# A change to a kernel

A Trainium2 kernel in raw Bass. Each change is traced through the code before it is run; then its result is given, and at the end why.

## The inputs

From the reference program:

~~~python
D_MODEL = 1024
BATCH = 1
SEQ = 128
DEPTH = 1
DEC_BATCH = 1
DEC_SEQ = 512
PAST_LEN = 128
GRID_W = 64
EPS = 1e-6
POOL_WIDTH = 256
POOL_GROUPS = 4
POOL_WINDOWS = (2, 4, 8, 16)
HYENA_WIDTH = 256
HYENA_BANDS = 16
HYENA_EMB = 1 + 2 * HYENA_BANDS
HYENA_FFN = 64
SCONV_WIDTH = 256
NA_HEADS = 8
NA_HEAD_DIM = 64
NA_WIDTH = NA_HEADS * NA_HEAD_DIM
NA_ROWS = 8
NA_COLS = 16
QBLK_COLS = 16
KBLK_COLS = 32
CTX_QBLK = 128
N_BRANCH = 4
IN_WIDTH = POOL_WIDTH + 3 * HYENA_WIDTH + 3 * SCONV_WIDTH + 3 * NA_WIDTH
MOE_GROUPS = 4
MOE_EXPERTS_PER_GROUP = 8
MOE_TOP_K = 2
MOE_D_FF = 256
kernel_name = 'hybrid_dit_step'
~~~

The reference program's inputs, by name, type and shape:

~~~text
x_prompt: float32 [1, 128, 1024]
x_sample: float32 [1, 512, 1024]
cache_k: float32 [1, 1, 128, 8, 64]
cache_v: float32 [1, 1, 128, 8, 64]
c: float32 [1, 1024]
c_ctx: float32 [1024]
w_ada: float32 [1, 1024, 6144]
b_ada: float32 [1, 6144]
norm_mix: float32 [1, 1024]
w_in: float32 [1, 1024, 3328]
w_gate: float32 [1, 1024, 4096]
b_gate: float32 [1, 4096]
pool_w: float32 [1, 4, 64, 64]
pool_scale: float32 [1, 256]
hyena_conv: float32 [1, 3, 768]
hyena_f1: float32 [1, 33, 64]
hyena_fb1: float32 [1, 64]
hyena_f2: float32 [1, 64, 64]
hyena_fb2: float32 [1, 64]
hyena_f3: float32 [1, 64, 256]
hyena_freq: float32 [1, 64]
hyena_decay: float32 [1, 256]
hyena_bias: float32 [1, 256]
sconv_w: float32 [1, 3, 256]
na_rpb: float32 [1, 8, 15, 31]
w_br_a: float32 [1, 256, 1024]
w_br_b: float32 [1, 256, 1024]
w_br_c: float32 [1, 256, 1024]
w_br_d: float32 [1, 512, 1024]
w_out: float32 [1, 1024, 1024]
norm_ffn: float32 [1, 1024]
w_route_group: float32 [1, 1024, 4]
b_route_group: float32 [1, 4]
w_route_exp: float32 [1, 4, 1024, 8]
b_route_exp: float32 [1, 4, 8]
w_e_gate: float32 [1, 4, 8, 1024, 256]
w_e_up: float32 [1, 4, 8, 1024, 256]
w_e_down: float32 [1, 4, 8, 256, 1024]
norm_final: float32 [1024]
~~~

## The kernel

This version passes the check below. Parts that the changes do not touch are left out, as marked.

~~~python
from contextlib import ExitStack
import numpy as np
import concourse.bass as bass
from concourse import mybir
F32 = mybir.dt.float32
U32 = mybir.dt.uint32
I32 = mybir.dt.int32
ALU = mybir.AluOpType
ACT = mybir.ActivationFunctionType
AX = mybir.AxisListType
P = 128
D = 1024
KD = D // P
TC, TL = 128, 512
T = TC + TL
NT = T // P
# ... lines 17 to 19 left out
EXPERTS = NG * NE
# ... lines 21 to 23 left out
PAD = 8
CPAD = PAD
# ... lines 26 to 31 stand in the diff
PIECES = [(0, 8), (8, 16), (24, 16), (40, 16), (56, 8)]
KEY0, KEYS = (0, 64, 192, 320), (192, 256, 256, 192)
# ... lines 34 to 37 left out
CAP = 64
HD2 = D // 2
BLOCKS = -(-T // CAP)
LIST = BLOCKS * CAP
NPAIR = 2 * T
# ... lines 43 to 49 stand in the diff
RANKS = list(range(EARLY))
for _i in range(PAIRED // 2):
    RANKS += [LONE + 2 * _i, LONE + 2 * _i + 1]
    RANKS += [(_double if _double and _n < 2 else _single).pop(0) for _n in range(min(EVERY - 2, len(_double) + len(_single)))]
# ... lines 54 to 64 left out
W0 = 384
# ... lines 66 to 74 left out
def pair(t):
    return [("p", t), ("pm", t), ("pn", t), ("p", t + 1)]
def layout(items):
    at, out = 0, {}
# ... lines 79 to 89 left out
def constants():
    f = np.float32
    blob = np.zeros((P, CB["_"][1]), f)
    def put(name, v):
        blob[:v.shape[0], CB[name][0]:CB[name][1]] = v
    i = np.arange(P)
# ... lines 96 to 102 stand in the diff
    put("slot0", np.tile(np.arange(EXPERTS) * float(LIST), (P, 1)))
    put("pair", np.stack([s * T + t * P + i for s in range(2) for t in range(NT)], 1))
# ... lines 105 to 130 left out
    def odd_dft(L):
        n = 3 * L // 2
        a = 2 * np.pi * ((2 * np.arange(n // 2)[None, :] + 1) * np.arange(n)[:, None] % (2 * n)) / (2 * n)
        fwd = np.concatenate([np.cos(a[:L]), -np.sin(a[:L])], 1)
# ... lines 135 to 146 stand in the diff
        w = f(2.0 * np.pi / L) * t
# ... lines 148 to 154 stand in the diff
        first = np.clip(q - 8, 0, GRID_W - 16)
        k = np.concatenate([np.tile(at + np.arange(n), GR) for at, n in pieces])[None, :]
        return np.where((k >= first) & (k < first + 16), 0.0, NEG)
    win = np.concatenate([window(1, PIECES[1:3]), window(0, PIECES[0:2]), window(3, PIECES[3:5])], 1).astype(f)
    return {"blob": blob, "dft": dft, "z": z, "lists": lists, "win": win}
HALVES = {n: (4 + i // 2, i % 2) for i, n in enumerate([0, 1, 2, 3, 4, 5, 6, 7, 8, 10, 12, 14, 16, 18, 21, 22])}
def make_steps():
# ... lines 162 to 169 stand in the diff
    for b in range(len(BRANCHES)):
        for dj in range(KD):
# ... lines 172 to 204 left out
    for t in range(NT):
# ... lines 206 to 208 left out
        if t:
            s += [("route", t - 1)]
        s += [("ob", t), ("ha", t)]
        if t:
            s += [("pos", t - 1)]
# ... lines 214 to 220 stand in the diff
assert len(AT) == len(STEPS)
def loads_of(step):
# ... lines 223 to 229 left out
    if k == "gate":
        n = step[1] * KD + step[2]
        early = [("ada",) + HALVES[n]] if n in HALVES else []
        return early + [("gate", step[1], step[2] // 2)]
    if k in ("gp", "gm", "gn", "gq"):
        n = step[1]
        early = [("ada",) + HALVES[i] for i in (n, n + 1) if i in HALVES] if k == "gp" else []
# ... lines 237 to 264 left out
def build(nc, I, O):
    with ExitStack() as ctx:
        def sb(name, n, parts=P, dt=F32):
            return ctx.enter_context(nc.sbuf_tensor(name, [parts, n], dt))
        def sem(name):
            return ctx.enter_context(nc.semaphore(name))
# ... lines 271 to 278 left out
        nrm = small[:, 33:37]
# ... lines 280 to 282 left out
        RY = sb("mixer_region", 6 * T)
        RQ = sb("qkv_region", 12 * T)
        RP = sb("padded_region", 8 * WPAD)
        RD = sb("dft_region", 8 * NBL + 2 * NBC + 6 * TL + 2 * TC)
        RB = sb("bias_region", 1792)
        RH = sb("hyena_region", 8800)
# ... lines 289 to 295 left out
        yT = RY[:, :].rearrange("p (j t) -> p j t", t=T)
# ... lines 297 to 303 left out
        zt = RQ[0:33, NT * D:NT * D + T]
        f1s = RQ[0:33, NT * D + T:NT * D + T + 64]
        f2s = RQ[0:64, NT * D + T + 64:NT * D + T + 128]
        f3s = RQ[0:64, NT * D + T + 128:NT * D + T + 384]
# ... lines 308 to 314 stand in the diff
            return adr[c % 2]
        ROW_OF = {5: 0, 2: 1, 4: 2, 3: 3}
# ... lines 317 to 333 stand in the diff
        sn = RH[0:64, 6144:6144 + 4 * T].rearrange("p (i t) -> p i t", i=4)
        bias = [RB[:, TAB * h:TAB * (h + 1)] if h < 2 else RH[:, TAB * (h - 2):TAB * (h - 1)] for h in range(HEADS)]
        hb = 6 * TAB
        raw = [RQ[:, 256 * h:256 * (h + 1)] if h < 2 else RH[:, hb + 1536 + 256 * (h % 2):hb + 1792 + 256 * (h % 2)]
# ... lines 338 to 386 left out
        idsel = RB[:, 128:448].rearrange("p (n e) -> p n e", e=EXPERTS)
        ranked = RB[:, 448:608].rearrange("p (t e) -> p t e", e=EXPERTS)
        early = RB[0:EXPERTS, 1640:1640 + 2 * CAP]
        ssq_first, ssq_part = small[:, 55:60], small[:, 60:65]
        idxT = RB[0:EXPERTS, 1056:1568]
        idx_pair = RB[:, 608:608 + PAIRED // 2]
        perm = RB[0:EXPERTS, 736:768]
# ... lines 394 to 397 left out
        atplace = RP[:, 2944:2944 + 2 * NT * 2 * CAP].rearrange("p (n j) -> p n j", j=2 * CAP)
# ... lines 399 to 410 left out
        ROWCOLS = 2 * EXPERTS + PAIRED // 2
        wsize, wprompt = take(ROWCOLS + 1), take(ROWCOLS + 1)
# ... lines 413 to 455 left out
        pair_ps = [ctx.enter_context(nc.psum_tensor(f"pair{i}", [P, 1024], F32)) for i in range(4)]
# ... lines 457 to 464 left out
        psum_full = [sem(f"psum_full{i}") for i in range(4)]
        psum_free = [sem(f"psum_free{i}") for i in range(4)]
        ring_full = [sem(f"ring_full{i}") for i in range(RING + HELD)]
        blob_in, vecs_in, x_in, filt_in, dft_in, cache_in, bias01_in, pw_in, route_in, nfin_in = (
            sem(n) for n in ("blob_in", "vecs_in", "x_in", "filt_in", "dft_in", "cache_in", "bias01_in",
                             "pw_in", "route_in", "nfin_in"))
        shift_ready, shift_done = sem("router_shift_products"), sem("router_shift_done")
        raw_out = [sem(f"mod_sums_out{h}") for h in range(2)]
        raw_in, brows_in, rows_made = sem("mod_sums_in"), sem("row_biases_in"), sem("mod_rows_made")
        rows_out, rows_in, list_init, list_out, places_done, perm_done = (
            sem(n) for n in ("rows_out", "rows_in", "list_init", "list_out", "places_done", "perm_done"))
        rpb_out, cond_in, ada_summed = sem("rpb_out"), sem("cond_in"), sem("modulation_summed")
        win_in, val_out, val_in = sem("window_in"), sem("values_out"), sem("values_in")
        h2_out = [sem(f"h2_out{i}") for i in range(2)]
        bias_in = [sem(f"bias_in{i}") for i in range(2)]
        x_again, kv_out, y_out = sem("x_again"), sem("kv_out"), sem("y_out")
        dve_own, act_own, pool_own = sem("dve_own"), sem("act_own"), sem("pool_own")
        (vec_done, scT_done, ssq_done, rms_done, xn_done, mod1_done, modulated, ident_in, rows_cleared, sin_in, sin_out, env_done, filt_done,
         abs_done, conv_done, u_done, hs_done, ysp_done, ya_pooled, yb_done, yc_done, padded_read, bias_ready01,
         bias_ready, exp_in, exp_out, merged_add, orow_done, mod_done, x1_done, ssq2_done, rms2_done,
         h2a_done, h2_done, gexp_in, gexp_out, mask_done, slots_done, flags_done, sel_done, list_ready) = (
            sem(n) for n in ("vec_done", "scT_done", "ssq_done", "rms_done", "xn_done", "mod1_done", "modulated", "ident_in", "rows_cleared", "sin_in",
# ... lines 487 to 491 left out
        def ps(step):
            return pair_ps[AT[step] % 4]
        def computed(eng, step):
            eng.wait_ge(psum_full[AT[step] % 4], AT[step] // 4 + 1)
        def drained(eng, step):
            eng.wait_ge(psum_free[AT[step] % 4], AT[step] // 4 + 1)
        def frees(ins, step):
            ins.then_inc(psum_free[AT[step] % 4], 1)
# ... lines 500 to 503 left out
        class Own:
            def __init__(self, eng, s):
                self.eng, self.s, self.n = eng, s, 0
            def put(self, ins):
                self.n += 1
                ins.then_inc(self.s, 1)
            def wait(self):
                self.eng.wait_ge(self.s, self.n)
            def link(self, ins):
                self.put(ins)
                self.wait()
# ... lines 515 to 523 left out
        USES = [len(range(u, NBLK, BUFS)) for u in range(BUFS)]
        xg = [RY[:, HD2 * i:HD2 * (i + 1)] for i in range(BUFS)]
        sil, hid, hidT = ([RY[:, 2 * D + P * (2 * n + i):2 * D + P * (2 * n + i + 1)] for i in range(2)]
                          for n in range(3))
        xgT = [RP[:, 2 * D + HD2 * i:2 * D + HD2 * (i + 1)].rearrange("p (k h b) -> p k h b", k=4, h=2)
               for i in range(2)]
        yg = [RP[:, 3 * D + HD2 * i:3 * D + HD2 * (i + 1)] for i in range(BUFS)]
        w_full = [sem(f"expert_weights{i}") for i in range(SETS)]
        wd_full = [sem(f"expert_second_weights{i}") for i in range(SETS)]
        xg_full = [sem(f"gathered{i}") for i in range(BUFS)]
        y_sent = [sem(f"scattered{i}") for i in range(BUFS)]
        xT_full, xT_free, gu_full, gu_free, dn_full, dn_free, sil_done, ht_full, ht_free, ids_ready = (
            sem(n) for n in ("moe_x_turned", "moe_x_drained", "moe_up_full", "moe_up_free", "moe_down_full",
                             "moe_down_free", "moe_silu_done", "moe_hidden_turned", "moe_hidden_drained",
                             "expert_ids_ready"))
        scatters_done, pool_steps = sem("scatters_done"), sem("pool_steps")
        input_sums, weight_sums, product_kept = (
            sem(n) for n in ("input_sums", "weight_sums", "product_kept"))
        x_rest = sem("x_again_latent")
        g_input_sums, g_weight_sums, g_kept, gate_mixed, gate_ready = (
            sem(n) for n in ("gate_input_sums", "gate_weight_sums", "gate_product_kept", "gates_mixed", "gates_ready"))
        flags_counted, further_turned = sem("further_counted"), sem("further_listed")
        FC_PS, FL_PS = pair_ps[2][:, 2 * P:3 * P], pair_ps[2][:, HD2 + 2 * P:HD2 + 3 * P]
        ov_idx_in, ov_idx_ready = sem("further_idx_in"), sem("further_idx_ready")
        ov_w = sem("further_weights")
        MX, MG, MH, MD = ([pair_ps[n][:, HD2 * i:HD2 * (i + 1)] for i in range(2)] for n in range(4))
# ... lines 550 to 557 stand in the diff
            eng.wait_ge(list_ready, 1)
            return eng.value_load(ovi[0:1, 2 * NOV:2 * NOV + 1].bitcast(I32), min_val=0, max_val=NOV)
        @block.sync
        def _(sp):
# ... lines 562 to 622 left out
            before = None
            for pos in range(SETS, EXPERTS):
                e = expert_at(pos)
                sp.wait_ge(gu_full, END[pos - SETS] + 1)
                load_up(e, pos % SETS, w_full[pos % SETS])
                if pos > SETS:
                    sp.wait_ge(dn_full, END[pos - 1 - SETS] + 1)
                    load_down(before, (pos - 1) % SETS, wd_full[(pos - 1) % SETS])
                before = e
# ... lines 632 to 653 left out
        def _(pool):
            own = Own(pool, pool_own)
# ... lines 656 to 677 left out
            for g in range(4):
                a = 64 * (g % 2)
# ... lines 680 to 686 stand in the diff
                                          [[RPB_C, HEADS * RPB_R], [-1, QC], [1, 2 * QC]])).then_inc(rpb_out, 16)
            for t in range(NT):
# ... lines 689 to 849 left out
        def _(act):
            own = Own(act, act_own)
# ... lines 852 to 1023 left out
            def turned(n, u):
# ... lines 1025 to 1027 left out
                act.activation(xgT[u].rearrange("p k h b -> p (k h b)"), MX[u], ACT.Copy).then_inc(xT_free, 1)
# ... lines 1029 to 1049 left out
        def _(dve):
            own = Own(dve, dve_own)
            link, put = own.link, own.put
            ts, tt, stt = dve.tensor_scalar, dve.tensor_tensor, dve.scalar_tensor_tensor
            dve.memset(RB[:, 0:32 * KD], 0.0).then_inc(rows_cleared, 1)
            put(dve.memset(RP[:, :], 0.0))
            def normalise():
                dve.wait_ge(rms_done, 1)
                link(dve.reciprocal(rstd, rms))
                for t in range(NT):
                    ts(xrow[:, t, :], xrow[:, t, :], rstd[:, t:t + 1], None, ALU.mult).then_inc(xn_done, 1)
# ... lines 1061 to 1068 left out
            def sine_argument(n, st):
# ... lines 1070 to 1085 left out
                ts(x, x, lim, -lim, ALU.min, ALU.max).then_inc(sin_in, 1)
            def hyena_convs(c):
# ... lines 1088 to 1094 left out
                conv3(cvt[:, 1, :], pt[:, SLOT[6 + c], :], taps(4 + c)).then_inc(conv_done, 1)
                dve.wait_ge(conv_done, 3 * c + 3)
# ... lines 1097 to 1102 stand in the diff
                xc, bg, cg = (pt[:, SLOT[t + c], :] for t in (8, 10, 12))
                w = v_("sconv_w")
# ... lines 1105 to 1108 left out
            def pool_mixer(j):
# ... lines 1110 to 1114 left out
                half = slice(64, P)
# ... lines 1116 to 1127 left out
                own.wait()
# ... lines 1129 to 1131 left out
            def sum_weights(t):
# ... lines 1133 to 1141 left out
                tt(S4, A12, S2, ALU.subtract).then_inc(weight_sums, 1)
            def spread(t, h, a, b):
# ... lines 1144 to 1147 left out
                own.wait()
# ... lines 1149 to 1186 left out
            def route(t):
# ... lines 1188 to 1214 left out
            def pair_weights():
                gl = lg[:, :, 0:NG]
                link(tt(gx[0], gl, r5[0].unsqueeze(2).to_broadcast([P, NT, NG]), ALU.subtract))
                tt(r5[3], r5[2], r5[1], ALU.subtract).then_inc(gexp_in, 1)
                dve.wait_ge(gexp_out, 1)
                link(dve.tensor_reduce(r5[5], gx[1], AX.X, ALU.add))
                link(ts(r5[6], r5[4], 1.0, None, ALU.add))
                link(tt(r5[7], r5[5], r5[6], ALU.mult))
                link(dve.reciprocal(wA, r5[7]))
                link(tt(wB, wA, r5[4], ALU.mult))
                by_tile = signed.rearrange("p (s t) -> p s t", t=NT)
                both = small[:, 0:2 * NT].rearrange("p (s t) -> p s t", t=NT)
                put(ts(by_tile[:, :, 0:1], both[:, :, 0:1], -1.0, None, ALU.mult))
                link(dve.tensor_copy(by_tile[:, :, 1:NT], both[:, :, 1:NT]))
                computed(dve, ("blocks",))
                put(tt(idsel[:, 0:NT, :], selA.rearrange("p t g e -> p t (g e)"),
                       signed[:, 0:NT].unsqueeze(2).to_broadcast([P, NT, EXPERTS]), ALU.mult))
                put(tt(idsel[:, NT:2 * NT, :], selB.rearrange("p t g e -> p t (g e)"),
                       signed[:, NT:2 * NT].unsqueeze(2).to_broadcast([P, NT, EXPERTS]), ALU.mult))
                own.wait()
                dve.sem_inc(weights_ready, 1)
            def lists(t):
# ... lines 1237 to 1247 left out
                own.wait()
                dve.sem_inc(places_done, 1)
            def spectrum(kt):
                st = ("dft", kt)
                m = P if kt < 3 else NBC
                re, im = ps(st)[0:m, 0:256], ps(st)[0:m, 512:768]
# ... lines 1254 to 1266 left out
                put(tt(ysp[0:m, yr, :], t4[0], t4[1], ALU.subtract))
                tt(ysp[0:m, yi, :], t4[2], t4[3], ALU.add).then_inc(ysp_done, 1)
            def hyena_out(c):
                st = ("idft", c)
# ... lines 1271 to 1277 stand in the diff
                own.wait()
                put(tt(outs[0], outs[0], both(x0[:, c, :])[0], ALU.mult))
                tt(outs[1], outs[1], both(x0[:, c, :])[1], ALU.mult).then_inc(yb_done, 1)
# ... lines 1281 to 1329 left out
            def sum_gate_weights(n):
# ... lines 1331 to 1338 left out
                tt(S4, A12, S2, ALU.subtract).then_inc(g_weight_sums, 1)
            def sum_gate_input(n):
# ... lines 1341 to 1349 left out
                tt(T3, B22, B12, ALU.subtract).then_inc(g_input_sums, 1)
                dve.wait_ge(g_input_sums, 3 * alone(n) + 2)
                tt(T4, B21, T2, ALU.subtract).then_inc(g_input_sums, 1)
            def mix_gates(st):
# ... lines 1354 to 1365 left out
                elif k == "gn":
# ... lines 1367 to 1370 left out
                    own.wait()
                    frees(tt(s, left, s, ALU.add), st)
                else:
                    drained(dve, ("gn", n))
                    put(tt(two[:, 0:HALF], left, s, ALU.add))
                    own.wait()
                    dve.sem_inc(gate_mixed, 1)
                    dve.sem_inc(psum_free[AT[st] % 4], 1)
                drained(dve, st)
            def later_modulation():
# ... lines 1381 to 1384 left out
                stt(mrows[scale], mrows[scale], 1.0, nrows[scale], ALU.add, ALU.mult).then_inc(rows_made, 1)
            def sum_half(c, h):
# ... lines 1387 to 1392 left out
                for kt in range(KD):
                    for kind in range(2):
                        if kt == 0:
                            own.wait()
                            put(ts(sums[kind], w[:, 0, :], sc[:, kind, 0:1], None, ALU.mult))
                        else:
                            dve.wait_ge(dve_own, own.n - 1)
                            put(stt(sums[kind], w[:, kt, :], sc[:, kind, kt:kt + 1], sums[kind], ALU.mult, ALU.add))
                own.wait()
                dve.sem_inc(ada_summed, 1)
# ... lines 1403 to 1412 left out
            for st in STEPS:
                k = st[0]
                if k in ("f1", "f2"):
                    sine_argument(0 if k == "f1" else 1, st)
# ... lines 1417 to 1429 stand in the diff
                elif k == "vec":
                    normalise()
                elif k == "adaT":
# ... lines 1433 to 1446 left out
                    if st[1] == 3:
# ... lines 1448 to 1451 left out
                        tt(T3, B22, B12, ALU.subtract).then_inc(input_sums, 1)
                        tt(T4, B21, T2, ALU.subtract).then_inc(input_sums, 1)
# ... lines 1454 to 1485 left out
                elif k == "v" and st[1] == 0:
# ... lines 1487 to 1489 left out
                    tt(T4, B21, T2, ALU.subtract).then_inc(input_sums, 1)
# ... lines 1491 to 1533 left out
                elif k in ("oa", "ob"):
                    t, h = st[1], int(k == "ob")
                    kind, half = min(t, 1), slice(HD2 * h, HD2 * (h + 1))
# ... lines 1537 to 1548 left out
                    tt(x1[:, t, half], x1[:, t, half], tmp, ALU.add).then_inc(x1_done, 1)
# ... lines 1550 to 1564 left out
                elif k == "lead":
# ... lines 1566 to 1569 left out
                    own.wait()
# ... lines 1571 to 1576 left out
                    ts(lead_diag, c_("ident", 32)[:, 0:EXPERTS], lead_more, None, ALU.mult).then_inc(lead_chosen, 1)
                elif k == "leadids":
# ... lines 1579 to 1582 left out
                    own.wait()
                elif k == "count":
# ... lines 1585 to 1589 left out
                    own.wait()
                    link(ts(keys, keys, kcol, None, ALU.is_gt))
                    link(dve.tensor_reduce(rank, keys, AX.X, ALU.add))
                    ts(perm, c_("ranks", 32), rank, None, ALU.is_equal).then_inc(perm_done, 1)
                elif k == "ids":
# ... lines 1595 to 1597 left out
                    dve.sem_inc(ids_ready, 1)
                elif k == "blocks":
# ... lines 1600 to 1605 left out
                    for b in range(2):
                        ins = tt(idxT[:, P * (2 + b):P * (3 + b)].rearrange("e (h b j) -> e h b j", h=2, b=2)[:, :, b, :],
                                 *(x.unsqueeze(1).to_broadcast([EXPERTS, 2, HALFCAP]) for x in
                                   (ps(st)[0:EXPERTS, 0:HALFCAP], early[:, 0:HALFCAP])), ALU.add)
                        if b == 0:
# ... lines 1611 to 1639 stand in the diff
                           ALU.mult, ALU.add))
                    for b in range(2):
                        ins = ts(idx[b].bitcast(U32), ps(st)[:, EXPERTS * b:EXPERTS * (b + 1)], 2.0, c_("half"),
                                 ALU.mult, ALU.add)
                        if b == 0:
# ... lines 1645 to 1650 stand in the diff
            link(ts(paired, rank, LONE - 0.5, None, ALU.is_gt))
            put(tt(fl5[0:32, 0:1], fl5[0:32, 0:1], paired, ALU.mult))
# ... lines 1653 to 1656 left out
            for h in range(2):
                at, half = slice(CAP * h, CAP * (h + 1)), slice(HD2 * h, HD2 * (h + 1))
                put(dve.tensor_copy(mod_latent[at], rowb[at, 1, half]))
                put(tt(mod_more[at], rowb[at, 0, half], rowb[at, 1, half], ALU.subtract))
            own.wait()
# ... lines 1662 to 1692 left out
            def result(n, b, u, sent, col):
                stt(mod_of[u], mod_more, wprompt[:, col:col + 1], mod_latent, ALU.mult, ALU.add).then_inc(mod_made, 1)
# ... lines 1695 to 1698 left out
                stt(yg[b], MD[u], wsize[:, col:col + 1], mod_of[u], ALU.mult, ALU.mult).then_inc(dn_free, 1)
            def result_of(n):
                at, b = BLOCK[n]
                col = 2 * EXPERTS + (at[0] - FIRST) // EVERY if len(at) == 2 else EXPERTS * b + at[0]
# ... lines 1703 to 1711 stand in the diff
                    list_further()
# ... lines 1713 to 1716 left out
            with dve.If(n > 0):
                with dve.Fori(0, n) as i:
# ... lines 1719 to 1723 left out
                    stt(wsize[:, ROWCOLS:ROWCOLS + 1], wfurther, -1.0, wfurther, ALU.mult, ALU.max).then_inc(further_weighed, 1)
                    ts(wprompt[:, ROWCOLS:ROWCOLS + 1], wfurther, 0.0, None, ALU.is_lt).then_inc(further_weighed, 1)
# ... lines 1726 to 1728 left out
            for n in range(NT + 1):
# ... lines 1730 to 1735 left out
                if n:
# ... lines 1737 to 1739 left out
                    stt(x1[:, t, :], x1[:, t, :], rstd[:, t:t + 1], fin_n, ALU.mult, ALU.mult).then_inc(fin_done, 1)
        @block.tensor
        def _(pe):
# ... lines 1743 to 1746 left out
            def turn(out, in_, n=P):
                return pe.transpose(out, in_, ident[0:n, 0:n])
# ... lines 1749 to 1787 left out
            def attention_s(m):
# ... lines 1789 to 1793 left out
                if t:
# ... lines 1795 to 1800 stand in the diff
                    drained(pe, STEPS[n - 4])
# ... lines 1802 to 1813 left out
                elif k == "f2":
                    pe.wait_ge(sin_out, 1)
# ... lines 1816 to 1822 stand in the diff
                    for c in range(2):
                        for kind, tl in enumerate(((0,), (1, 2, 3, 4))):
                            for t in tl:
                                ins = mm(p_[:, 2 * c + kind:2 * c + kind + 1], env[:, t, P * c:P * (c + 1)],
# ... lines 1827 to 1855 left out
                elif k in ("p", "pm", "pn"):
# ... lines 1857 to 1859 left out
                    else:
# ... lines 1861 to 1881 stand in the diff
                elif k == "idft":
                    c = st[1]
                    pe.wait_ge(ysp_done, 4)
                    for i in range(2):
# ... lines 1886 to 1893 stand in the diff
                    ins = wide(p_, pwb[:, st[1], :], pooled[:, st[1], :], True, True)
# ... lines 1895 to 1994 left out
                elif k in ("oa", "ob"):
                    t, half = st[1], int(k == "ob")
                    ins = out_half(t, half, BEGUN if t and not half else 0, KD)
                elif k in ("ha", "hb"):
                    t, half = st[1], int(k == "hb")
# ... lines 2000 to 2002 left out
                    pe.wait_ge(x1_done, 2 * t + half + 1)
# ... lines 2004 to 2049 left out
                elif k == "blocks":
                    pe.wait_ge(places_done, NT)
                    drained(pe, ("early",))
# ... lines 2053 to 2073 stand in the diff
            def count_further():
                pe.wait_ge(flags_done, 1)
                mm(FC_PS[0:32, 0:1], c_("before")[0:32, 0:32], cnt[0:32, 0:1], start=True, stop=True)
                mm(FC_PS[0:1, 8:9], cnt[0:32, 0:1], c_("ones")[0:32, 0:1], start=True, stop=True).then_inc(flags_counted, 1)
            def list_further():
                nb = BLOCKS
                pe.wait_ge(sel_done, nb)
                ids = c_("blk", 32).rearrange("p (b i) -> p b i", i=2)
# ... lines 2082 to 2103 left out
            def turn_hidden(n, u, freed):
# ... lines 2105 to 2107 left out
                turn(MH[u][:, 0:P], hid[u]).then_inc(ht_full, 1)
# ... lines 2109 to 2142 left out
            def up_of(n):
                at = BLOCK[n][0]
                if len(at) == 1:
                    pos = at[0]
                    up(n, n % 2, pos % SETS, w_full[pos % SETS], 32 * (pos // SETS + 1), n - 1)
                    return
                for pos in at:
                    pe.wait_ge(w_full[pos % SETS], 32 * (pos // SETS + 1))
                up_two(n, n % 2, [pos % SETS for pos in at])
            def down_of(n):
                at = BLOCK[n][0]
                if len(at) == 1:
                    pos = at[0]
                    down(n, n % 2, pos % SETS, wd_full[pos % SETS], 32 * (pos // SETS + 1), n - 1)
                    return
# ... lines 2158 to 2171 stand in the diff
                    list_further()
            down_of(NBLK - 1)
# ... lines 2174 to 2186 left out
_OUTS = [(1, TC, D), (1, TL, D), (1, 1, TC, HEADS, HD), (1, 1, TC, HEADS, HD)]
def kernel(**inputs):
# ... lines 2189 to 2201 left out
    outs = [nc.dram_tensor(f"out_{i}", shape, F32, kind="ExternalOutput").ap() for i, shape in enumerate(_OUTS)]
# ... lines 2203 to 2205 left out
~~~

## The check

Each version is built for the chip and then run in the instruction-level simulator with its race detector on. The run must end, and the outputs must be finite and agree with the reference within bounds. A version can fail by a data race, a semaphore race, a deadlock, NaN or inf, wrong values, a read of memory that it has not written, or a refusal by the build. The simulator fills memory that was never written with NaN and refuses most reads of bytes that still belong to an earlier tile. The race detector takes semaphore waits and drains, with what follows from them, as order. Queue order serves between TensorE's matmuls and transposes, except in the row-tile case below; on another engine it does not order a compute instruction's write after an earlier compute instruction's read, whatever the distance. It also counts as data races, when nothing orders them, two engines on one PSUM bank and 32-partition quadrant, reads included; two matmuls from different row tiles of one tiling mode into one bank and quadrant; and two Pool instructions in which different Q7 cores both read or both write the same 16 partitions, the cores being counted from each operand's start partition. A wait on an engine's compute instruction covers its earlier compute instructions. Most reads of SBUF or PSUM bytes last written under another tensor's name are refused, padding included.

## Change 1, to the kernel above

~~~diff
--- before.py
+++ after.py
@@ -26,6 +26,8 @@
 LPAD = PAD + TC + PAD
 WPAD = LPAD + TL + PAD
 NBL, NBC = 3 * TL // 4, 3 * TC // 4
+HL = TL // 2
+NR, IW = HL + 1, HL + 4
 RPB_R, RPB_C = 15, 31
 RPB_PAD = 64
 QC, GR = 16, TL // GRID_W
@@ -43,7 +45,7 @@
 NOV = 20
 EARLY, WIDE, PAIRED = 4, 6, 12
 LONE = EXPERTS - PAIRED
-EARLY_FROM = 15
+EARLY_FROM = 12
 HALFCAP = CAP // 2
 FIRST, EVERY = EARLY, 5
 _double, _single = list(range(EARLY, EARLY + WIDE)), list(range(EARLY + WIDE, LONE))
@@ -96,7 +98,8 @@
     put("ident", np.eye(P))
     put("ones", np.ones((P, P)))
     put("before", i[:, None] < i[None, :])
-    dist = np.concatenate([np.abs(np.arange(TC) - TC // 2) / (TC / 2), np.abs(np.arange(TL) - TL // 2) / (TL / 2)])
+    folded = np.concatenate([np.arange(HL, TL), np.arange(HL - 1, -1, -1)])
+    dist = np.concatenate([np.abs(np.arange(TC) - TC // 2) / (TC / 2), np.abs(folded - TL // 2) / (TL / 2)])
     put("negdist", -dist.reshape(NT, P).T)
     put("gid", np.tile(np.arange(NG) - 64.0, (P, 1)))
     put("eid", np.tile(np.arange(NE) - 64.0, (P, 1)))
@@ -135,12 +138,18 @@
         b = a[L // 2:L // 2 + L].T * 1.0
         inv = np.concatenate([np.cos(b), -np.sin(b)], 0) * (2.0 / n)
         return fwd.astype(f), inv.astype(f)
-    fl, il = odd_dft(TL)
+    turn = np.pi * (2 * np.arange(NBL) + 1) / (2 * NBL)
+    half = turn[None, :] * (np.arange(HL) + 0.5)[:, None]
+    fl = np.concatenate([np.cos(half), -np.sin(half)], 1)
+    back = turn[:, None] * np.arange(NR)[None, :]
+    il = np.zeros((2 * NBL, IW))
+    il[:, :NR] = np.concatenate([np.cos(back), -np.sin(back)], 0) / NBL
+    fl, il = fl.astype(f), il.astype(f)
     fc, ic = odd_dft(TC)
     icp = np.zeros((2, P, TC), f)
     icp[:, :NBC] = ic.reshape(2, NBC, TC)
-    dft = np.concatenate([fl.reshape(4, P, 2 * NBL).transpose(1, 0, 2).reshape(P, -1), fc,
-                          il.reshape(6, P, TL).transpose(1, 0, 2).reshape(P, -1),
+    dft = np.concatenate([fl.reshape(2, P, 2 * NBL).transpose(1, 0, 2).reshape(P, -1), fc,
+                          il.reshape(6, P, IW).transpose(1, 0, 2).reshape(P, -1),
                           icp.transpose(1, 0, 2).reshape(P, -1)], 1)
     def embed(L):
         t = np.arange(L, dtype=f)
@@ -148,7 +157,7 @@
         bands = np.linspace(1e-4, 15, 16, dtype=f)
         a = (w[:, None] * bands).astype(f)
         return np.concatenate([(t / f(L - 1))[:, None], np.cos(a), -np.sin(a)], 1).T
-    z = np.concatenate([embed(TC), embed(TL)], 1).astype(f)
+    z = np.concatenate([embed(TC), embed(TL)[:, folded]], 1).astype(f)
     lists = np.full((EXPERTS, LIST), 2.0 * NPAIR, f)
     def window(block, pieces):
         q = QC * block + i[:, None] % QC
@@ -162,8 +171,8 @@
     s = [("cond",), ("vec",), ("ada", 0)] + [("xT", t) for t in range(NT)]
     s += [("ada", 1), ("adaT", 0), ("ada", 2), ("adaT", 1), ("adaT", 2), ("ada", 3), ("adaT", 3)]
     s += [("p", 2), ("f1",), ("p", 3), ("f2",)] + pair(4) + [("f3", 0), ("f3", 1)]
-    s += pair(6) + [("nrm",)] + pair(8) + pair(10) + [("uT", 0), ("uT", 1)] + pair(12) + pair(0) + [("dft", k) for k in range(4)]
-    s += [("v", t) for t in range(NT)]
+    s += pair(6) + [("nrm",)] + pair(8) + pair(10) + [("uT", 0), ("uT", 1)] + pair(12) + pair(0)
+    s += [("v", 0), ("v", 1)] + [("dft", k) for k in range(4)] + [("v", t) for t in range(2, NT)]
     s += pair(14) + pair(16) + pair(18) + pair(20) + [("pw", 0), ("pw", 1), ("idft", 0), ("idft", 1)]
     s += [("krow",)]
     n = 0
@@ -214,7 +223,7 @@
         if t == 2:
             s += [("lead",)]
         s += [("hb", t)]
-    s += [("route", NT - 1), ("early",), ("count",), ("pos", NT - 1), ("ids",), ("blocks",), ("perm",), ("wlist",), ("wperm",)]
+    s += [("route", NT - 1), ("early",), ("count",), ("pos", NT - 1), ("ids",), ("blocks",), ("perm",)]
     return s
 STEPS = make_steps()
 AT = {s: n for n, s in enumerate(STEPS)}
@@ -308,7 +317,7 @@
         vrows = [RQ[:, NT * D + T + 384 + P * n:NT * D + T + 384 + P * (n + 1)] for n in range(2)]
         decay = RQ[:, NT * D + T + 640:NT * D + T + 896]
         pt = RP[:, :].rearrange("p (s t) -> p s t", s=8)
-        fl_n = 4 * 2 * NBL
+        fl_n = 2 * 2 * NBL
         wide_sc = RB[:, 0:32 * KD].rearrange("p (k n) -> p k n", n=32)
         adr = [RD[:, 512 * i:512 * (i + 1)] for i in range(2)]
         def ada_row(c):
@@ -317,17 +326,21 @@
         part_rows = [RB[0:64, 1280 + CW_ * h:1280 + CW_ * (h + 1)] for h in range(2)]
         mrows, brows, nrows = (RD[0:64, 6144 + P * i:6144 + P * (i + 1)] for i in range(3))
         apart = RH[:, 8192:8704].rearrange("p (h n) -> p h n", h=2)
-        FLt = RD[:, 0:fl_n].rearrange("p (k f) -> p k f", k=4)
+        FLt = RD[:, 0:fl_n].rearrange("p (k f) -> p k f", k=2)
         FC = RD[:, fl_n:fl_n + 2 * NBC]
         il = fl_n + 2 * NBC
-        IL = RD[:, il:il + 6 * TL].rearrange("p (k t) -> p k t", k=6)
-        IC = RD[:, il + 6 * TL:il + 6 * TL + 2 * TC].rearrange("p (k t) -> p k t", k=2)
+        IL = RD[:, il:il + 6 * IW].rearrange("p (k t) -> p k t", k=6)
+        dft_n = il + 6 * IW + 2 * TC
+        IC = RD[:, il + 6 * IW:dft_n].rearrange("p (k t) -> p k t", k=2)
         merged = RD[:, 0:KD * T].rearrange("p (k t) -> p k t", k=KD)
         UF = RH[:, 0:2560].rearrange("p (t c) -> p t c", t=NT)
         hsp = RH[:, 2560:3072].rearrange("p (i c) -> p i c", i=2)
         tsp = RH[:, 3072:4096].rearrange("p (i c) -> p i c", i=4)
         cvt = RH[:, 2560:2560 + 2 * WPAD].rearrange("p (i t) -> p i t", i=2)
         ysp = RH[:, 4096:6144].rearrange("p (i c) -> p i c", i=8)
+        ahead = RH[:, 5376:5888].rearrange("p (t c) -> p t c", t=2)
+        even_odd = [RH[:, at:at + 2 * HL].rearrange("p (i j) -> p i j", i=2) for at in (5376, 4096)]
+        odd_out = RH[:, 3072:3072 + 2 * IW].rearrange("p (c r) -> p c r", c=2)
         env = RH[:, 4096:4096 + 1280].rearrange("p (t c) -> p t c", t=NT)
         x0 = RH[:, 6144:6144 + 2 * WPAD].rearrange("p (i t) -> p i t", i=2)
         uc = RH[:, 6144 + 2 * WPAD:6144 + 4 * WPAD].rearrange("p (i t) -> p i t", i=2)
@@ -550,8 +563,12 @@
         fin_d = [RR[:, 2 * D * i:2 * D * (i + 1)].rearrange("p (s d) -> p s d", s=2) for i in range(NT)]
         fin_in = [sem(f"pair_rows_in{t}") for t in range(NT)]
         fin_sum, fin_sq, fin_rms, fin_done = (sem(f"final_{n}") for n in ("sum", "x2", "rms", "done"))
+        folded_u = sem("hyena_input_folded")
         weights_ready, mod_made, further_weighed = (
             sem(n) for n in ("pair_weights_ready", "row_modulation", "further_weights_ready"))
+        weights_listed, weights_spread, weights_ordered = (
+            sem(n) for n in ("pair_weights_listed", "pair_weights_spread", "pair_weights_in_order"))
+        WL_PS, WP_PS = pair_ps[1][0:EXPERTS, 256:256 + 2 * CAP], pair_ps[1][:, 768:896]
         lead_chosen, lead_ready = sem("early_experts_chosen"), sem("early_expert_ids_ready")
         block = ctx.enter_context(nc.Block())
         def n_further(eng):
@@ -680,7 +697,7 @@
                 pool.dma_start(pwb[a:a + 64, g // 2, a:a + 64], I["pool_w"][0, g]).then_inc(pw_in, 16)
             for c in range(4):
                 computed(pool, ("adaT", c))
-            pool.dma_start(RD[:, :], I["dft"]).then_inc(dft_in, 16)
+            pool.dma_start(RD[:, 0:dft_n], I["dft"]).then_inc(dft_in, 16)
             pool.dma_start(list_d.rearrange("(e t) a -> e (t a)", e=EXPERTS), I["lists"]).then_inc(list_init, 16)
             pool.dma_start(weight_d.rearrange("(e t) a -> e (t a)", e=EXPERTS), I["lists"]).then_inc(list_init, 16)
             pool.dma_start(rpb_d, bass.AP(I["rpb"].tensor, RPB_PAD + RPB_C // 2 - 8,
@@ -1097,6 +1114,9 @@
                 n = WPAD - 2 * PAD
                 tt(uc[:, c, PAD:PAD + n], cvt[:, 0, PAD:PAD + n], cvt[:, 1, PAD:PAD + n], ALU.mult).then_inc(u_done, 1)
                 dve.wait_ge(u_done, c + 1)
+                behind, before = uc[:, c, LPAD + HL:LPAD + TL], uc[:, c, LPAD + HL - 1:LPAD - 1:-1]
+                tt(even_odd[c][:, 0, :], behind, before, ALU.add).then_inc(folded_u, 1)
+                tt(even_odd[c][:, 1, :], behind, before, ALU.subtract).then_inc(folded_u, 1)
             def short_conv(c):
                 for t in (8 + c, 10 + c, 12 + c):
                     drained(dve, ("p", t))
@@ -1271,7 +1291,11 @@
                 computed(dve, st)
                 outs = (yT[:, 2 + c, 0:TC], yT[:, 2 + c, TC:T])
                 put(ts(outs[0], ps(st)[:, W0:W0 + TC], nrm[:, 2 * c:2 * c + 1], None, ALU.mult))
-                frees(ts(outs[1], ps(st)[:, W0 + TC:1024], nrm[:, 2 * c + 1:2 * c + 2], None, ALU.mult), st)
+                odd = odd_out[:, c, 0:NR]
+                link(ts(odd, ps(st)[:, 512:512 + NR], nrm[:, 2 * c + 1:2 * c + 2], None, ALU.mult))
+                put(stt(outs[1][:, HL - 1:TL], ps(st)[:, 0:NR], nrm[:, 2 * c + 1:2 * c + 2], odd, ALU.mult, ALU.add))
+                frees(stt(yT[:, 2 + c, TC + HL - 2:TC - 1:-1], ps(st)[:, 1:HL], nrm[:, 2 * c + 1:2 * c + 2],
+                          odd[:, 1:HL], ALU.mult, ALU.subtract), st)
                 drained(dve, st)
                 for s in range(2):
                     put(stt(outs[s], both(uc[:, c, :])[s], v_("hyena_bias")[:, c:c + 1], outs[s], ALU.mult, ALU.add))
@@ -1417,13 +1441,20 @@
                 elif k == "f3":
                     computed(dve, st)
                     dve.wait_ge(env_done, NT)
-                    ts_, n = ((0, 4) if st[1] == 0 else (4, 1))
-                    frees(tt(UF[:, ts_:ts_ + n, 256:512],
-                             ps(st)[:, 0:256 * n].rearrange("p (t c) -> p t c", t=n), env[:, ts_:ts_ + n, :],
-                             ALU.mult), st)
-                    drained(dve, st)
-                    f = UF[:, ts_:ts_ + n, 256:512]
-                    stt(env[:, ts_:ts_ + n, :], f, -1.0, f, ALU.mult, ALU.max).then_inc(abs_done, 1)
+                    if st[1] == 0:
+                        filt = UF[:, 0:3, 256:512]
+                        frees(tt(filt, ps(st)[:, 0:768].rearrange("p (t c) -> p t c", t=3), env[:, 0:3, :], ALU.mult), st)
+                        drained(dve, st)
+                        stt(env[:, 0:3, :], filt, -1.0, filt, ALU.mult, ALU.max).then_inc(abs_done, 1)
+                    else:
+                        frees(tt(ahead, ps(st)[:, 0:512].rearrange("p (t c) -> p t c", t=2), env[:, 3:5, :], ALU.mult), st)
+                        drained(dve, st)
+                        stt(env[:, 3:5, :], ahead, -1.0, ahead, ALU.mult, ALU.max).then_inc(abs_done, 1)
+                        behind = UF[:, 1:3, 256:512]
+                        tt(UF[:, 3:5, 256:512], behind, ahead, ALU.subtract).then_inc(filt_done, 1)
+                        dve.wait_ge(filt_done, 1)
+                        dve.wait_ge(abs_done, 1)
+                        tt(behind, behind, ahead, ALU.add).then_inc(filt_done, 1)
                 elif k == "nrm":
                     computed(dve, st)
                     frees(dve.reciprocal(nrm, ps(st)[:, 0:4]), st)
@@ -1611,29 +1642,6 @@
                             put(ins)
                     own.wait()
                     frees(ins, st)
-                elif k == "wlist":
-                    pair_weights()
-                    computed(dve, ("perm",))
-                    computed(dve, st)
-                    for b in range(2):
-                        put(dve.tensor_copy(idxT[:, P * b:P * (b + 1)].rearrange("e (h j) -> e h j", h=2),
-                                            ps(st)[0:EXPERTS, CAP * b:CAP * (b + 1)].unsqueeze(1)
-                                            .to_broadcast([EXPERTS, 2, CAP])))
-                    for b in range(2):
-                        ins = dve.tensor_copy(idxT[:, P * (2 + b):P * (3 + b)].rearrange("e (h b j) -> e h b j", h=2, b=2)
-                                              [:, :, b, :], ps(st)[0:EXPERTS, 0:HALFCAP].unsqueeze(1)
-                                              .to_broadcast([EXPERTS, 2, HALFCAP]))
-                        if b == 0:
-                            put(ins)
-                    own.wait()
-                    frees(ins, st)
-                elif k == "wperm":
-                    computed(dve, st)
-                    link(ts(wprompt[:, 0:ROWCOLS], ps(st)[:, 0:ROWCOLS], -1.0, None, ALU.mult))
-                    link(tt(wsize[:, 0:ROWCOLS], ps(st)[:, 0:ROWCOLS], wprompt[:, 0:ROWCOLS], ALU.max))
-                    ins = ts(wprompt[:, 0:ROWCOLS], ps(st)[:, 0:ROWCOLS], 0.0, None, ALU.is_lt)
-                    own.wait()
-                    frees(ins, st)
                 elif k == "perm":
                     computed(dve, st)
                     put(ts(idx_pair.bitcast(U32), ps(st)[:, 2 * EXPERTS:2 * EXPERTS + PAIRED // 2], 2.0, c_("half"),
@@ -1645,6 +1653,24 @@
                             put(ins)
                     own.wait()
                     frees(ins, st)
+                    pair_weights()
+            def spread_weights():
+                computed(dve, ("perm",))
+                dve.wait_ge(weights_listed, 1)
+                for b in range(2):
+                    put(dve.tensor_copy(idxT[:, P * b:P * (b + 1)].rearrange("e (h j) -> e h j", h=2),
+                                        WL_PS[:, CAP * b:CAP * (b + 1)].unsqueeze(1).to_broadcast([EXPERTS, 2, CAP])))
+                for b in range(2):
+                    put(dve.tensor_copy(idxT[:, P * (2 + b):P * (3 + b)].rearrange("e (h b j) -> e h b j", h=2, b=2)
+                                        [:, :, b, :], WL_PS[:, 0:HALFCAP].unsqueeze(1)
+                                        .to_broadcast([EXPERTS, 2, HALFCAP])))
+                own.wait()
+                dve.sem_inc(weights_spread, 1)
+            def weights_of_rows():
+                dve.wait_ge(weights_ordered, 1)
+                link(ts(wprompt[:, 0:ROWCOLS], WP_PS[:, 0:ROWCOLS], -1.0, None, ALU.mult))
+                link(tt(wsize[:, 0:ROWCOLS], WP_PS[:, 0:ROWCOLS], wprompt[:, 0:ROWCOLS], ALU.max))
+                link(ts(wprompt[:, 0:ROWCOLS], WP_PS[:, 0:ROWCOLS], 0.0, None, ALU.is_lt))
             put(ts(early_narrow, rank, EARLY - 0.5, None, ALU.is_lt))
             link(ts(narrow, rank, EARLY + WIDE - 0.5, None, ALU.is_gt))
             put(tt(narrow, narrow, early_narrow, ALU.add))
@@ -1703,9 +1729,13 @@
                 result(n, n % BUFS, n % 2, 16 * (n // BUFS), col)
             for n in range(NBLK):
                 hidden(n, n % 2)
+                if n == 0:
+                    spread_weights()
                 if n:
                     result_of(n - 1)
                 hidden_turned(n, n % 2)
+                if n == 0:
+                    weights_of_rows()
                 if n == LATE - 3:
                     count_further()
                 elif n == LATE - 2:
@@ -1795,6 +1825,14 @@
                     at, w = TC + KEY0[t - 1], KEYS[t - 1]
                     ins = mm(p_[:, TC:TC + w], q, kT[a:a + HD, j, at:at + w], start=True, stop=True)
                 return ins
+            def into_order(out):
+                for b in range(2):
+                    mm(out[:, EXPERTS * b:EXPERTS * (b + 1)], idxT[:, P * b:P * (b + 1)], perm, start=True, stop=True)
+                for b in range(2):
+                    ins = mm(out[:, 2 * EXPERTS:2 * EXPERTS + PAIRED // 2], idxT[:, P * (2 + b):P * (3 + b)],
+                             perm[:, FIRST + b:FIRST + b + EVERY * (PAIRED // 2 - 1) + 1:EVERY], start=(b == 0),
+                             stop=(b == 1))
+                return ins
             for n, st in enumerate(STEPS):
                 k, p_ = st[0], ps(st)
                 if n >= 4:
@@ -1816,7 +1854,7 @@
                     ins = wide(p_, f2s, sn[:, 2, :], True, True, 64)
                 elif k == "f3":
                     pe.wait_ge(sin_out, 2)
-                    for i, t in enumerate(range(4) if st[1] == 0 else (4,)):
+                    for i, t in enumerate(range(3) if st[1] == 0 else (3, 4)):
                         ins = mm(p_[:, 256 * i:256 * (i + 1)], sn[:, 3, P * t:P * (t + 1)], f3s, start=True, stop=True)
                 elif k == "nrm":
                     pe.wait_ge(abs_done, 2)
@@ -1861,21 +1899,23 @@
                         ins = project(t, KD // 2 if t == 2 else 0, KD)
                 elif k == "uT":
                     c = st[1]
-                    pe.wait_ge(u_done, c + 1)
-                    for t in range(NT):
-                        at = CPAD if t == 0 else LPAD + P * (t - 1)
-                        ins = turn(p_[:, W0 + P * t:W0 + P * (t + 1)], uc[:, c, at:at + P])
+                    pe.wait_ge(folded_u, 2 * c + 2)
+                    turn(p_[:, W0:W0 + P], uc[:, c, CPAD:CPAD + P])
+                    for t in range(4):
+                        ins = turn(p_[:, W0 + P * (t + 1):W0 + P * (t + 2)],
+                                   even_odd[c][:, t // 2, P * (t % 2):P * (t % 2 + 1)])
                 elif k == "dft":
                     kt = st[1]
                     if kt == 0:
                         pe.wait_ge(dft_in, 16)
                         drained(pe, ("uT", 1))
+                        pe.wait_ge(filt_done, 2)
                     for im in range(2):
                         if kt < 3:
-                            for t in range(4):
+                            for t in range(2):
                                 a = NBL * im + P * kt
-                                ins = mm(p_[:, 512 * im:512 * (im + 1)], FLt[:, t, a:a + P], UF[:, 1 + t, :],
-                                         start=(t == 0), stop=(t == 3))
+                                ins = mm(p_[:, 512 * im:512 * (im + 1)], FLt[:, t, a:a + P], UF[:, 1 + 2 * im + t, :],
+                                         start=(t == 0), stop=(t == 1))
                         else:
                             ins = mm(p_[0:NBC, 512 * im:512 * (im + 1)], FC[:, NBC * im:NBC * (im + 1)], UF[:, 0, :],
                                      start=True, stop=True)
@@ -1886,8 +1926,9 @@
                         mm(p_[:, W0:W0 + TC], ysp[0:NBC, 6 + i, P * c:P * (c + 1)], IC[0:NBC, i, :],
                            start=(i == 0), stop=(i == 1))
                     for i in range(6):
-                        ins = mm(p_[:, W0 + TC:1024], ysp[:, i, P * c:P * (c + 1)], IL[:, i, :],
-                                 start=(i == 0), stop=(i == 5))
+                        at = 512 * (i // 3)
+                        ins = mm(p_[:, at:at + NR], ysp[:, i, P * c:P * (c + 1)], IL[:, i, 0:NR],
+                                 start=(i % 3 == 0), stop=(i % 3 == 2))
                 elif k == "pw":
                     pe.wait_ge(ya_pooled, 4)
                     pe.wait_ge(pw_in, 64)
@@ -2053,21 +2094,9 @@
                     for s in range(2):
                         ins = mm(p_[0:EXPERTS, 0:2 * CAP], idsel[:, NT * s + NT - 1, :], atplace[:, NT * s + NT - 1, :],
                                  start=(s == 0), stop=(s == 1))
-                elif k == "wlist":
-                    pe.wait_ge(weights_ready, 1)
-                    for i in range(2 * NT):
-                        ins = mm(p_[0:EXPERTS, 0:2 * CAP], idsel[:, i, :], atplace[:, i, :], start=(i == 0),
-                                 stop=(i == 2 * NT - 1))
-                elif k in ("perm", "wperm"):
-                    drained(pe, ("blocks",) if k == "perm" else ("wlist",))
-                    for b in range(2):
-                        ins = mm(p_[:, EXPERTS * b:EXPERTS * (b + 1)],
-                                 idxT[:, P * b:P * (b + 1)], perm,
-                                 start=True, stop=True)
-                    for b in range(2):
-                        ins = mm(p_[:, 2 * EXPERTS:2 * EXPERTS + PAIRED // 2], idxT[:, P * (2 + b):P * (3 + b)],
-                                 perm[:, FIRST + b:FIRST + b + EVERY * (PAIRED // 2 - 1) + 1:EVERY], start=(b == 0),
-                                 stop=(b == 1))
+                elif k == "perm":
+                    drained(pe, ("blocks",))
+                    ins = into_order(p_)
                 ins.then_inc(psum_full[n % 4], 1)
             for st in STEPS[-4:]:
                 drained(pe, st)
@@ -2158,14 +2187,26 @@
                 for pos in at:
                     pe.wait_ge(wd_full[pos % SETS], 32 * (pos // SETS + 1))
                 down_two(n, n % 2, [pos % SETS for pos in at])
+            def list_weights():
+                pe.wait_ge(weights_ready, 1)
+                for i in range(2 * NT):
+                    ins = mm(WL_PS, idsel[:, i, :], atplace[:, i, :], start=(i == 0), stop=(i == 2 * NT - 1))
+                ins.then_inc(weights_listed, 1)
+            def order_weights():
+                pe.wait_ge(weights_spread, 1)
+                into_order(WP_PS).then_inc(weights_ordered, 1)
             turn_x(0, 0, 0, 16, 0)
             for n in range(NBLK):
                 up_of(n)
                 if n + 1 < NBLK:
                     turn_x(n + 1, (n + 1) % BUFS, (n + 1) % 2, 16 * ((n + 1) // BUFS + 1), n)
+                if n == 0:
+                    list_weights()
                 if n:
                     down_of(n - 1)
                 turn_hidden(n, n % 2, n - 1)
+                if n == 0:
+                    order_weights()
                 if n == LATE - 3:
                     count_further()
                 elif n == LATE - 2:
~~~

### Trace

1. Hunks in order.
 - Constants: `HL`=256, `NR`=257, `IW`=260; `EARLY_FROM` 15 to 12.
 - Tables: `folded` order for `negdist` and `z`; smaller `fl` and `il`.
 - Steps: `("v",0)`, `("v",1)` move ahead of the `dft` steps; `wlist` and `wperm` go.
 - Buffers: `FLt`, `IL`, `IC`, `dft_n` in RD; `ahead`, `even_odd`, `odd_out` in RH.
 - Semaphores and PSUM: `folded_u`, `weights_listed`, `weights_spread`, `weights_ordered`; `WL_PS` and `WP_PS` in `pair_ps[1]`.
 - Pool: the dft DMA is cut to `dft_n`.
 - Vector: folds in `hyena_convs`, recombination in `hyena_out`, new `f3`, `pair_weights()` at `perm`, `spread_weights` and `weights_of_rows` in the expert loop.
 - Tensor: `uT`, `dft`, `idft`, `f3` changed; `list_weights` and `order_weights` run at n=0.

2. Is the folded transform right? `folded` gives 256..511, then 255..0. Tiles 1-2 hold h[256+j] and tiles 3-4 hold h[255-j]. Their sum pairs with cos(w(j+.5)) and their difference with -sin, which is the transform about 255.5. The product is centred at 511, and the kept full indices 256..767 are r = -255..256. With period 768 the aliases 513 and -512 lie beyond ±511. The scale 2/n = 1/384 = 1/`NBL`. The arithmetic holds.

3. Are the output slices right? `outs[1][:, HL-1:TL]` has 257 elements, as does `ps(st)[:, 0:NR]`. `TC+HL-2:TC-1:-1` runs 382..128, 255 elements, matching `1:HL`. The sign is C+S forward and `ALU.subtract` backward. The counts agree.

4. PSUM in `idft`: context uses 384:512, the cosine sums use 0:257 (both bank 0), the sine sums 512:769 (bank 1). The context group ends before the cosine group's `start`, so clearing its written bits loses no data.

5. `f3`: three tiles fill 0:768, with no matmul across column 512; the second step fills 0:512. The in-place `tt(behind, behind, ahead, ALU.add)` follows the read by the subtract; `dve.wait_ge(filt_done, 1)` orders them, and that wait covers the earlier `stt` too. PE takes `filt_done` 2 before `dft`. Any other increment of that older name would be in lines left out.

6. RH overlaps: `ahead` and `even_odd[0]` share 5376:5888. The last read of `ahead` precedes the `conv_done` and `u_done` waits in `hyena_convs`, which cover earlier Vector work. `even_odd[1]` at 4096:4608 lies on `env`, which PE reads in `nrm`; where `hyena_convs(1)` is called is left out, so this stays undecided. `odd_out` 3072:3592 lies on `tsp`; `computed(dve, st)` for `idft` follows PE's `pe.wait_ge(ysp_done, 4)`, so those reads are over.

7. Removed blocks: `wlist` ran inside STEPS. The loop `for st in STEPS[-4:]: drained(pe, st)` therefore held PE until the weight lists had been made and drained, before any expert work. Now only `ids`, `blocks` and their neighbours up to `perm` are drained there. What did that order protect?

8. `list_weights` reads `atplace[:, i, :]` for i = 0..9. `atplace = RP[:, 2944:2944 + 2 * NT * 2 * CAP]` is RP 2944:4224, and i=0 is 2944:3072.
 `xgT[1] = RP[:, 2*D + HD2 : 2*D + 2*HD2]` is RP 2560:3072. The two share columns 2944:3072 on all 128 partitions.
 Who writes `xgT[1]`? `act.activation(xgT[u]..., MX[u], ACT.Copy).then_inc(xT_free, 1)` with u=1, for block 1.

9. PE at n=0 issues `up_of(0)`, then `turn_x(1, 1, 1, 16, 0)`, then `list_weights()`. The turn of block 1 lets ScalarE copy `MX[1]` into `xgT[1]`. Could something hold that copy until `list_weights` has read i=0? `turn_x(1)` is issued before `list_weights`, so the fill of `MX[1]` says nothing of the later matmuls. `weights_listed` is awaited in the printed code only by `spread_weights` on Vector. ScalarE needs `MX[1]` and a free `xgT[1]`, which is never used before block 1.
 Could the copy be held behind something later in `turned(1,1)`, whose lines are partly left out? The buffer is next read by `up_of(1)`, which PE issues after `order_weights`; no new wait for ScalarE appears in the diff.
 So ScalarE's write and PE's read of RP 2944:3072 are unordered. If the copy lands first, weights are also computed from gathered rows.

10. The PSUM side. `MG` is `pair_ps[1]` in halves of 512 columns, so `MG[0]` is its bank 0 and `MG[1]` its bank 1. `WL_PS` is `pair_ps[1][0:32, 256:384]`: bank 0, quadrant 0, the bank that `up_of(0)` fills for n%2=0. Its columns are disjoint, yet the bank is shared.
 After `gu_full` 1, ScalarE's silu and Vector's `hidden(0, 0)` read that bank. PE meanwhile reaches `list_weights`, whose only wait is `pe.wait_ge(weights_ready, 1)`. That increment comes from `pair_weights()` in the `perm` branch, well before `hidden(0, 0)`, so it does not order these reads. `turn_x` carries 0 as its freed count here. The Trainium skill's PSUM page says a TensorE write and another engine's access to one bank and quadrant collide even at disjoint columns.

11. `WP_PS` at 768:896 is in `MG[1]`'s bank. After `order_weights` PE goes on to n=1, where `up_of(1)` writes `MG[1]` with freed count n-1 = 0, while `weights_of_rows` reads `WP_PS` three times on Vector. Nothing printed makes PE wait for those reads; `weights_ordered` runs the other way.

12. Deadlock? PE's `order_weights` waits for `weights_spread`, which Vector gives after `hidden(0, 0)`, which needs only block 0's up product and silu. Vector's `weights_of_rows` follows `hidden_turned(0, 0)`, and PE issues `turn_hidden(0)` before `order_weights`. No cycle is visible.

13. Weighing: the Hyena rewrite checks out where printed. Moving the weight matmuls into the expert loop exposes unordered pairs, among them `atplace` against `xgT[1]`, `WL_PS` against the readers of `MG[0]`, and `WP_PS` against `up_of(1)`. A detector that goes by order rather than timing should report these even when the timing happens to be kind. Wrong weights could follow, but the race should be met first. The forecast is a data race.

Verdict before the run: it fails with a data race (chance of passing: 6 in 100).

### Result

The version failed with a data race.

~~~text
PsumBankConflict: PSUM bank conflict (core 0): Activation READ(pair1) and the earlier PE WRITE(pair1) both use PSUM bank 2, partitions 0-31, and nothing orders them: the earlier instruction is PE instruction #1773 and engine Activation is only synchronized with PE instructions through #1761.
Prior Instruction I-8259 :  PE Matmult out=[dt.float32@pair1_set+256:[[1024, 32], [1, 128]]] in=[dt.float32@padded_region_set+3840:[[5312, 128], [1, 128]], dt.float32@bias_region_set+352:[[1792, 128], [1, 32]]] start_tensor_calc=False stop_tensor_calc=False tile_size=(128, 32) tile_position=(0, 0) 
Current Instruction I-2278 : ACT Activation wait:S[moe_up_full]>=1 out=[dt.float32@mixer_region_set+2048:[[3840, 128], [1, 128]]] in=[dt.float32@pair1_set:[[1024, 128], [1, 128]], 0, 1, 0] func=ActivationFunctionType.Silu  update:S[moe_silu_done]++1
~~~

## Trying a fix

Step 10 found this: PE #1773 is the i=7 matmul of `list_weights` into `pair1`+256; the silu read is ordered only through #1761. Steps 9 and 11 name siblings. A repair needs an idle bank, `MD[1]`, and `list_weights` before block 1's turn.

~~~diff
--- before.py
+++ after.py
@@ -569,5 +569,5 @@
         weights_listed, weights_spread, weights_ordered = (
             sem(n) for n in ("pair_weights_listed", "pair_weights_spread", "pair_weights_in_order"))
-        WL_PS, WP_PS = pair_ps[1][0:EXPERTS, 256:256 + 2 * CAP], pair_ps[1][:, 768:896]
+        WL_PS, WP_PS = pair_ps[3][0:EXPERTS, 512:512 + 2 * CAP], pair_ps[3][:, 768:896]
         lead_chosen, lead_ready = sem("early_experts_chosen"), sem("early_expert_ids_ready")
         block = ctx.enter_context(nc.Block())
@@ -2199,8 +2199,8 @@
             for n in range(NBLK):
                 up_of(n)
+                if n == 0:
+                    list_weights()
                 if n + 1 < NBLK:
                     turn_x(n + 1, (n + 1) % BUFS, (n + 1) % 2, 16 * ((n + 1) // BUFS + 1), n)
-                if n == 0:
-                    list_weights()
                 if n:
                     down_of(n - 1)
~~~

`MD[1]` is first written by `down_of(1)`, which needs Vector's turned hidden block 1 and hence follows `weights_of_rows`. `weights_spread` separates the two uses inside the bank. With `list_weights` issued before `turn_x(1)`, the fill that ScalarE awaits also covers the `atplace` reads. No wait cycle appears. The remaining risk is a left-out buffer that overlays `idsel`, `idxT` or `perm` during the expert loop, so a pass is likely but not assured. Chance of passing: 80 in 100.

The patched version passed the check.

The pass confirms the bank move and the earlier `list_weights()` together; neither hunk ran alone, and the patched version was not run on a chip. The patch cures the fault. The forecast's account of block 1's down product and ScalarE's wait guesses at left-out lines. PE now waits for `weights_ready` before block 1's turn, giving up that overlap. A ScalarE wait on `weights_listed` before that copy would be another place.

## Why change 1 failed

The bank and quadrant decide, not the columns: two engines there need an order. Before the change, `wlist` and `wperm` were steps, and `drained(pe, st)` over the last four ended their PSUM use before expert work.

On a chip the result could be wrong: where the two accesses overlap in time, the PSUM skill page gives this pair as `PSUM_COLLISION`, mostly with wrong data for the reader. That page and the message decide the case.

The trace in hindsight. The forecast of a data race was right. Step 10 decided it and holds: same bank, disjoint columns, `weights_ready` too early. The overlap that steps 8 and 9 find and the placement in step 11 recount correctly, but no message named those two pairs, so they stay likely. The patched version has neither: `list_weights()` precedes block 1's turn, and `WP_PS` has left `MG[1]`'s bank. Its pass settles, for the simulator, the open `env` doubt of step 6, the transform of steps 2 to 4 and the deadlock question of step 12. Steps 9 to 11 rested partly on left-out bodies of `turned`, `hidden` and `up`.

To carry over. When matmuls move out of a drained phase into a pipelined loop, check by PSUM bank and quadrant, not by column, who else uses their output bank there. Check also which loop buffers overlap their operands.
